# A change to a kernel

A Trainium2 kernel in Tile. Each change is traced through the code before it is run; then its result is given, and at the end why.

## The inputs

From the reference program:

~~~python
D_MODEL = 1024
BATCH = 1
SEQ = 1024
DEPTH = 1
GDN_HEADS = 4
GDN_HEAD_DIM = 128
GDN_WIDTH = GDN_HEADS * GDN_HEAD_DIM
GDN_CONV = 4
GDN_CHUNK = 64
DIL_HEADS = 8
DIL_HEAD_DIM = 64
DIL_WIDTH = DIL_HEADS * DIL_HEAD_DIM
DIL_PATTERNS = ((128, 1), (512, 4), (2048, 16))
BAND_BLOCK = 128
MIX_WIDTH = GDN_WIDTH + DIL_WIDTH
IN_COLS = 3 * GDN_WIDTH + GDN_WIDTH + 2 * GDN_HEADS + 3 * DIL_WIDTH
D_FF = 2816
FFN_CONV = 3
EPS = 1e-6
kernel_name = "hymba_gdn_dilated_convffn"
_drawn_inputs = setup_inputs
def setup_inputs(seed: int = 0) -> dict:
    key = jax.random.key(seed)
    ks = jax.random.split(key, 14)
    f32 = jnp.float32
    x = jax.random.normal(ks[0], (BATCH, SEQ, D_MODEL), f32)
    norm1_w = 1.0 + 0.02 * jax.random.normal(ks[1], (DEPTH, D_MODEL), f32)
    w_in = jax.random.normal(ks[2], (DEPTH, D_MODEL, IN_COLS), f32) * D_MODEL ** -0.5
    conv_qkv_w = jax.random.normal(ks[3], (DEPTH, GDN_CONV, 3 * GDN_WIDTH), f32) * GDN_CONV ** -0.5
    a_log = jnp.log(jax.random.uniform(ks[4], (DEPTH, GDN_HEADS), f32, 1.0, 16.0))
    dt = jnp.exp(jax.random.uniform(ks[5], (DEPTH, GDN_HEADS), f32, math.log(1e-3), math.log(1e-1)))
    dt_bias = dt + jnp.log(-jnp.expm1(-dt))
    gdn_norm_w = 1.0 + 0.02 * jax.random.normal(ks[6], (DEPTH, GDN_HEAD_DIM), f32)
    w_out = jax.random.normal(ks[7], (DEPTH, MIX_WIDTH, D_MODEL), f32) * MIX_WIDTH ** -0.5
    norm2_w = 1.0 + 0.02 * jax.random.normal(ks[8], (DEPTH, D_MODEL), f32)
    w_up = jax.random.normal(ks[9], (DEPTH, D_MODEL, 2 * D_FF), f32) * D_MODEL ** -0.5
    ffn_conv_w = jax.random.normal(ks[10], (DEPTH, FFN_CONV, 2 * D_FF), f32) * FFN_CONV ** -0.5
    w_down = jax.random.normal(ks[11], (DEPTH, D_FF, D_MODEL), f32) * D_FF ** -0.5
    final_norm_w = 1.0 + 0.02 * jax.random.normal(ks[12], (D_MODEL,), f32)
    return {"x": x, "norm1_w": norm1_w, "w_in": w_in, "conv_qkv_w": conv_qkv_w,
            "a_log": a_log, "dt_bias": dt_bias, "gdn_norm_w": gdn_norm_w, "w_out": w_out,
            "norm2_w": norm2_w, "w_up": w_up, "ffn_conv_w": ffn_conv_w, "w_down": w_down,
            "final_norm_w": final_norm_w}
def setup_inputs(seed=0):
    import zlib
    import numpy as np
    out = dict(_drawn_inputs(seed))
    spreads = {}
    factors = {'norm1_w': 3.633, 'gdn_norm_w': 6.476, 'norm2_w': 12.03, 'final_norm_w': 8.342}
    for name, (base, spread) in spreads.items():
        noise = np.random.default_rng([zlib.crc32(name.encode()), seed]).standard_normal(out[name].shape)
        drawn = base * np.exp(spread * noise) if base else spread * noise
        out[name] = __import__('jax').numpy.asarray(drawn.astype(out[name].dtype))
    for name, factor in factors.items():
        out[name] = (out[name] * factor).astype(out[name].dtype)
    return out
~~~

## The kernel

This version passes the check below. Parts that the changes do not touch are left out, as marked.

~~~python
import numpy as np
from contextlib import ExitStack
import concourse.bass as bass
import concourse.tile as tile
from concourse import mybir
F32 = mybir.dt.float32
F32R = mybir.dt.float32r
AF = mybir.ActivationFunctionType
OP = mybir.AluOpType
AX = mybir.AxisListType
PSUM = bass.MemoryType.PSUM
DRAM = bass.MemoryType.DRAM
P = 128
S = 1024
KT = 8
H = 4
NCH = 8
FT = 22
NEG = -1.0e30
APART = 0.5
KSLACK = 1.0
EPS = 1e-6
SLOTS = {"kT": 2, "kU": 2, "dv": 2, "dw": 2, "kt": 4, "uy": 5, "qa": 4, "ev": 2, "go": 2, "Xa": 7, "Xb": 9}
TURNS = {"kT*": ("kT", "kU"), "dv*": ("dv", "dw"), "X": ("Xa",) * 7 + ("Xb",) * 9}
HTAGS = ("kU", "kU", "dw", "dw", "kt", "kt", "kt", "kt", "uy", "uy", "uy", "uy", "uy", "qa", "qa", "qa", "qa",
# ... lines 26 to 28 left out
PTAGS = ("Xb",) * 9 + ("Xa",) * 2
TOKEN = "pe"
SLACK = 3.0
HOP = 0.5
ASLACK = 1.2
MSLACK = 1.5
PSLACK = 0.5
TSLACK = -1.0, -1.1
SSLACK = -1.0
URGENT = 400
VISITS = ((("a0",),), (("a1", "b0"),), (("a2", "b1"), ("c0",)), (("a3", "b2"), ("c1", "d0")),
          (("b3",), ("c2", "d1")), (("c3", "d2"),), (("d3",),))
VISITS = [[[(s[0], int(s[1])) for s in run] for run in visit] for visit in VISITS]
DENSE = ([("k", 3), ("V", 0), ("V", 1)] + [(c, h) for h in range(4) for c in "qv"]
         + [("a", p, i) for p in range(4) for i in range(2)] + [("z", h) for h in range(4)])
class Weave:
    def __init__(self):
        self.pe = 0.0
        self.free = {}
        self.ready = {}
        self.made = {}
        self.used = {}
        self.rings = {}
        self.streams = []
        self.done = set()
    def add(self, level, gen):
        self.streams.append([self.pe, level, len(self.streams), gen])
    def slot(self, tile, tag, bufs):
        ring = self.rings.setdefault(tag, [])
        name = tile.tensor.name
        self.ready[name] = self.used.get(ring[-bufs], 0.0) if len(ring) >= bufs else 0.0
        ring.append(name)
        return tile
    def slot_free(self, tag, bufs):
        ring = self.rings.get(tag, [])
        return self.used.get(ring[-bufs], 0.0) - self.pe if len(ring) >= bufs else 0.0
    def account(self, engine, us, outs, ins, lag):
        names = [a.tensor.name for a in outs + ins]
        free = max(self.free.get(engine, 0.0), self.pe)
        t = max([free] + [d.get(n, 0.0) for n in names for d in (self.ready, self.made)]) + us
        self.free[engine] = free + us
        for n in names:
            self.used[n] = max(self.used.get(n, 0.0), t + lag)
        for a in outs:
            self.ready[a.tensor.name] = t + lag
    def product(self, us, out, *ins):
        names = [a.tensor.name for a in ins] + [out.tensor.name]
        self.pe = max([self.pe] + [self.ready.get(n, 0.0) for n in names]) + us
        for n in names:
            self.used[n] = max(self.used.get(n, 0.0), self.pe + 0.25)
        self.made[out.tensor.name] = self.pe + 0.25
    def need(self, *tiles, slack=0.0):
        return max([0.0] + [self.ready.get(t.tensor.name, 0.0) for t in tiles]) - self.pe + slack
    def until(self, name):
        while name not in self.done:
            yield 0.3
    def run(self):
        idle = 0
        while self.streams:
            ready = [s for s in self.streams if s[0] <= self.pe]
            if not ready:
                self.pe = min(s[0] for s in self.streams)
                idle += 1
# ... lines 92 to 101 left out
class Engine:
    def __init__(self, wv, eng, name, fixed, per, lag=0.28, first=None):
        self.args = wv, eng, name, fixed, per, lag, first
    def __getattr__(self, op):
        wv, eng, name, fixed, per, lag, first = self.args
        def call(*a, **kw):
            aps = [x for x in a + tuple(kw.values()) if hasattr(x, "tensor")]
            acc = [kw["accum_out"]] if "accum_out" in kw else []
            n = float(np.prod(aps[0].shape[1:]))
            us = 0.3 + 0.165 * n if kw.get("op") == OP.pow else fixed + per * n
            if "func" not in kw and acc and name == "scalar" and a[2] == AF.Square:
                us += 0.15
            wv.account(name, us, aps[:1] + acc, aps[1:], lag)
            if first is None:
                return getattr(eng, op)(*a, **kw)
            with first(offset=URGENT):
                return getattr(eng, op)(*a, **kw)
        return call
def hybrid_layer(tc, I, out):
    nc = tc.nc
    wv = Weave()
# ... lines 123 to 131 left out
    cp = es.enter_context(tc.tile_pool(name="cp", bufs=1))
    wp = es.enter_context(tc.tile_pool(name="wp", bufs=1))
    lp = es.enter_context(tc.tile_pool(name="lp", bufs=1))
    sp = es.enter_context(tc.tile_pool(name="sp", bufs=1))
    pp_ = es.enter_context(tc.tile_pool(name="pp", bufs=2, space=PSUM))
    dp = es.enter_context(tc.tile_pool(name="dp", bufs=1, space=DRAM))
    def tile_(pool, shape, dt, name, tag, bufs):
        return wv.slot(pool.tile(list(shape), dt, name=name, tag=tag, bufs=bufs), tag, bufs)
    turns = {}
    def A(name, tag, dt=F32, shape=(P, 1024)):
        if tag in TURNS:
            i = turns[tag] = turns.get(tag, -1) + 1
            tag = TURNS[tag][i % len(TURNS[tag])]
        return tile_(lp, shape, dt, name, tag, SLOTS[tag])
    def X(name, dt=F32R):
        return A(name, "X", dt)
    def const(name, shape, src=None):
        t = cp.tile(list(shape), F32, name=name)
        if src is not None:
            sy.dma_start(t, src)
        return t
    order = mybir.DependencyInfo(mybir.DependencyClass.NoSync, mybir.DependencyReason.DATA)
    def after(inst, anchor, reason="keeps a slot free until it is needed"):
        tc.add_manual_dep(inst.ins, anchor.ins.name, order, reason=reason)
    def mm(dst, lhs, rhs, us, start=True, stop=True, **kw):
        tc.stamp_issue_order_token(nc.tensor.matmul(dst, lhs, rhs, start=start, stop=stop, **kw).ins, TOKEN)
        wv.product(us, dst, lhs, rhs)
    def tp(dst, src, idt=None, us=0.11):
        tc.stamp_issue_order_token(nc.tensor.transpose(dst, src, ident if idt is None else idt).ins, TOKEN)
        wv.product(us, dst, src)
    def mm3(dst, lhs, rhs, first, last, **kw):
        us = 0.2135 * rhs[0].shape[-1] / 512
        mm(dst, lhs[0], rhs[0], us, first, False, **kw)
        mm(dst, lhs[0], rhs[1], us, False, False, **kw)
        mm(dst, lhs[1], rhs[0], us, False, last, **kw)
    last = {}
    def split(src, hi, lo):
        last["whi"] = ac.activation(hi, src, AF.Copy)
        return ve.tensor_tensor(lo, src, hi.bitcast(F32), op=OP.subtract)
    def raw_weight(src, n=1024):
        st = tile_(wp, [P, n], F32, "wst", "wst", 2)
        sy.dma_start(st, src)
        return st
    def weight(src, n=1024, st=None, spare=False):
        if st is None:
            st = raw_weight(src, n)
        hi = tile_(wp, [P, n], F32R, "whi", "whi", 2)
        lo = tile_(wp, [P, n], F32R, "wlo", "wlo", 2)
        if spare:
            ac.activation(hi, st, AF.Copy)
            po_.tensor_tensor(lo, st, hi.bitcast(F32), op=OP.subtract)
        else:
            split(st, hi, lo)
        return hi, lo
    def wk_by_halves(src):
        st = raw_weight(src)
        hi = tile_(wp, [P, 1024], F32R, "whi", "whi", 2)
        lo = tile_(wp, [P, 1024], F32R, "wlo", "wlo", 2)
        for h in range(2):
            sl = half(h)
            ua.activation(hi[:, sl], st[:, sl], AF.Copy)
            uv.tensor_tensor(lo[:, sl], st[:, sl], hi[:, sl].bitcast(F32), op=OP.subtract)
        return [t.rearrange("p (k m) -> p k m", k=KT) for t in (hi, lo)]
    def wk(src, st=None):
        return [t.rearrange("p (k m) -> p k m", k=KT) for t in weight(src, st=st)]
# ... lines 197 to 202 left out
    def rsqrt(dst, src, n):
        po_.tensor_tensor(dst, src, mhalf[:, :n], op=OP.pow)
    mixer = dp.tile([8, P, S], F32, name="mixer")
    mdram = dp.tile([H, 32, 1024], F32, name="mdram")
    gdram = dp.tile([NCH * H, P], F32, name="gdram")
    xdram = dp.tile([H, 32, 1024], F32, name="xdram")
    xtdram = dp.tile([H, 32, 1024], F32, name="xtdram")
    apark = dp.tile([4, 2, P, S], F32, name="apark")
    vpark = dp.tile([S, 512], F32, name="vpark")
    qpark = dp.tile([H, P, S], F32, name="qpark")
    atpark = dp.tile([H, P, S], F32, name="atpark")
    ddram = dp.tile([7, 8, P], F32, name="ddram")
    ndram = dp.tile([S], F32, name="ndram")
    odram = dp.tile([H, 32, 4 * S], F32, name="odram")
    xpark = dp.tile([KT, P, S], F32, name="xpark")
    upark = dp.tile([FT, P, S], F32, name="upark")
    def bank(tag, name="ps"):
        return tile_(pp_, (P, 512), F32, name, tag, 2)
    def next_bank(tag, *tiles, slack=0.0):
        while max(wv.need(*tiles), wv.slot_free(tag, 2)) + slack > 1e-3:
            yield max(wv.need(*tiles), wv.slot_free(tag, 2)) + slack
        return bank(tag)
    def half(i):
        return slice(i * 512, i * 512 + 512)
    def v8(t):
        return t.rearrange("p (c t) -> p c t", c=NCH)
# ... lines 229 to 233 left out
    def split_x(xt, k, sl):
        hi, lo = xs[k]
        inst = ua.activation(hi[:, sl], xt[:, sl], AF.Copy, scale=n1[:, k:k + 1])
        if k == 0:
            after(inst, his[0] if sl.start else whis[0], "in the order of arrival")
        if k == 1:
            after(inst, whis[1], "the weights come first")
        his[k:] = [inst]
        lo_of[0] = uv.scalar_tensor_tensor(lo[:, sl], xt[:, sl], n1[:, k:k + 1], hi[:, sl].bitcast(F32), op0=OP.mult,
                                           op1=OP.subtract)
    def split_first(src, hi, lo):
        whis.append(ua.activation(hi, src, AF.Copy))
        if len(whis) == 3:
            after(whis[2], his[1], "in the order of arrival")
        return uv.tensor_tensor(lo, src, hi.bitcast(F32), op=OP.subtract)
    his, los, lo_of, sqs, whis = [], [], [None], [], []
    def square(k, hi, lo):
        sq = A("sq", "qa")
        late = "the products wait for the splits first"
        after(ac.activation(sq, xts[k], AF.Square), hi, late)
        sqs.append(sq)
        if k == 1:
            after(ve.tensor_tensor(acc, sqs[0], sq, op=OP.add), lo, late)
        elif k > 1:
            after(ve.tensor_tensor(acc, acc, sq, op=OP.add), lo, late)
    for k in range(KT):
        xt = A("xt", ("kT*", "dv*")[k % 2])
        xts.append(xt)
        if k % 2 == 0:
            wst = tile_(wp, [P, 2, 384], F32, "wst", "wst", 2) if k < 4 else A("wst", "ev", shape=(P, 2, 384))
            whi, wlo = [A(nm, "uy", F32R, (P, 2, 384)) if k < 4 else A(nm, "kt", F32R, (P, 2, 384))
                        for nm in ("whi", "wlo")]
            wk0.append((whi, wlo))
        xs.append((X("xhi"), X("xlo")))
        if k == 0:
            sy.dma_start(wst[:, 0, :], I["w0"][0, :, 0])
# ... lines 270 to 276 left out
        else:
# ... lines 278 to 286 left out
            split_x(xt, k, slice(0, S))
        los.append(lo_of[0])
        if k > 1:
            square(k - 2, his[k], los[k])
# ... lines 291 to 338 left out
        yield wv.need(acc, slack=11.0)
# ... lines 340 to 357 left out
    beta = sp.tile([P, NCH, H], F32, name="beta")
    gc = sp.tile([P, NCH, H], F32, name="gc")
    ngam = sp.tile([P, NCH, H], F32, name="ngam")
    ngc = sp.tile([P, NCH, H], F32, name="ngc")
    def gates():
# ... lines 363 to 370 left out
        yield wv.need(barow, slack=2.0)
        pt = yield from next_bank("atr", barow)
        for c in range(NCH):
            mm(pt[:, c * 8:(c + 1) * 8], barow[:, c * P:(c + 1) * P], sel, 0.215)
            if c % 2:
                yield APART
        yield from wv.until("rst")
        ba = sp.tile([P, NCH, 8], F32, name="ba")
        ve.tensor_tensor(ba, pt[:, :64].rearrange("p (c j) -> p c j", c=NCH),
# ... lines 380 to 383 left out
        zt = sp.tile([P, NCH, H], F32, name="zt")
        ve.tensor_tensor(zt, ba[:, :, H:], dtb[:, None, :].to_broadcast([P, NCH, H]), op=OP.add)
        az = sp.tile([P, NCH, H], F32, name="az")
# ... lines 387 to 390 left out
        ea = sp.tile([P, H], F32, name="ea")
        ac.activation(ea, alog, AF.Exp)
        g = sp.tile([P, NCH, H], F32, name="g")
# ... lines 394 to 407 left out
    def scaled(pair, name, by_class=False, tag="ev", t=None, hs=(0, 1)):
        if t is None:
            t = A(name, tag)
        for h in hs:
            sl = half(h)
            if by_class:
                ve.tensor_tensor(t[:, sl].rearrange("p (n c u) -> p n u c", n=4, c=4),
                                        pair[h].rearrange("p (n u c) -> p n u c", n=4, c=4),
                                        rstdB[:, sl].rearrange("p (n u c) -> p n u c", n=4, c=4), op=OP.mult)
            else:
                ve.tensor_tensor(t[:, sl], pair[h], rstdB[:, sl], op=OP.mult)
        return t
    klast = []
    kends = {}
    def conv_silu(xr, j, name, tag):
# ... lines 423 to 432 left out
        th = ac.activation(xr, y, AF.Tanh, scale=0.5)
        klast.append(ve.scalar_tensor_tensor(y, xr, 1.0, y, op0=OP.add, op1=OP.mult))
        kends[j - 4] = th, klast[-1]
        return y
    def silu2(xr, name):
        y = A(name, "ev")
        ac.activation(y, xr, AF.Tanh, scale=0.5)
        ve.scalar_tensor_tensor(y, y, 1.0, xr, op0=OP.add, op1=OP.mult)
        return y
    def small(name, bufs=2):
        return tile_(sp, (P, NCH), F32, name, name, bufs)
    G = [dict() for _ in range(H)]
    T = {}
    gated = {}
    def first_keys():
        xr = [scaled(pst[2 * h:2 * h + 2], "xr", tag=("ev", "ev", "qa")[h]) for h in range(3)]
        for h in range(3):
            T["k", h] = conv_silu(xr[h], 4 + h, "kT", "kT*")
            wv.add(3, kprep(h))
            yield wv.need(T["k", h])
    def dense():
        yield from wv.until("first")
        yield from wv.until("norms")
        wv.add(2, first_keys())
        srcs, tiles = [], 0
        for col in DENSE:
            if col[0] == "V":
                srcs += [I["wv"][j] for j in range(4)]
            else:
                srcs.append(I["wi"][tiles])
                tiles += 1
        place = [0]
        raw = [raw_weight(srcs[0])]
        nxt = [weight(None, st=raw.pop())]
        raw.append(raw_weight(srcs[1]))
        def take():
            w = nxt.pop()
            i = place[0] = place[0] + 1
            if i < len(srcs):
                nxt.append(weight(None, st=raw.pop(), spare=i >= 17))
            if i + 1 < len(srcs):
                raw.append(raw_weight(srcs[i + 1]))
            return w
        def values_by_token(g):
# ... lines 477 to 493 left out
        for i, col in enumerate(DENSE):
# ... lines 495 to 498 left out
            if kind == "z":
                yield from wv.until(("o", h))
            w = [t.rearrange("p (k m) -> p k m", k=KT) for t in take()]
            pair = []
            for hh in range(2):
                pt = bank("hf")
                yield wv.need(pt, *w)
                for k in range(KT):
                    mm3(pt, [t[:, k, :] for t in w], [t[:, half(hh)] for t in xs[k]], k == 0, k == KT - 1)
                    yield 0.0
                pair.append(pt)
                if hh == 0:
                    xr = A("aqkv" if kind == "a" else "xr", "go" if kind == "k" else "ev")
# ... lines 512 to 531 left out
    def tokens(src, dst, scale=None, ss=None):
        for hh in range(2):
            pt = yield from next_bank("atr", src)
            for c in range(4):
                i = 4 * hh + c
                tp(pt[:, c * P:(c + 1) * P], src[:, i * P:(i + 1) * P])
            if dst is not None and scale is None:
                ua.activation(dst[:, half(hh)], pt, AF.Copy)
            for c in range(4):
                i = 4 * hh + c
                if scale is not None:
                    ua.activation(dst[:, i * P:(i + 1) * P], pt[:, c * P:(c + 1) * P], AF.Copy,
                                         scale=scale[:, i:i + 1])
                if ss is not None:
                    sq = tile_(sp, [P, P], F32, "sq", ("osq", "w2", "w3", "r2", "r3", "w1", "r1", "w0")[i], 1)
                    ua.activation(sq, pt[:, c * P:(c + 1) * P], AF.Square, accum_out=ss[:, i:i + 1])
        return dst
    def kprep(h):
        d = G[h]
        kT = T["k", h]
        yield from wv.until("gates")
        yield wv.need(gc)
        dec = A("dec", ("dv", "dw")[h % 2])
# ... lines 555 to 562 left out
        def decays():
            for c in range(NCH):
                inst = ac.activation(v8(dec)[:, c, :], v8(dec)[:, c, :], AF.Exp, bias=ngc[:, c, h:h + 1])
                after(inst, kends[h][0], late)
                if h:
                    after(inst, last["whi"], "products wait for the weights first")
# ... lines 569 to 575 left out
        yield wv.need(kT, slack=SLACK + 1.5 * (h == 0))
# ... lines 577 to 602 left out
        d.update(kT=kT, dec=dec, ge=ge, nk=nk, bp=bp, ke=ke, um=um)
# ... lines 604 to 606 left out
    def qprep(h, qT):
        d = G[h]
        yield from wv.until(("k", h))
        yield wv.need(qT, slack=SLACK)
        ssq = small("ssq")
# ... lines 612 to 615 left out
        at = A("at", "qa", shape=(P, NCH, P))
# ... lines 617 to 631 left out
    def vprep(h, vT):
        yield from wv.until(("q", h))
        yield wv.need(vT, slack=SLACK)
        G[h]["vtok"] = yield from tokens(vT, A("vtok", ("dv", "dw")[h % 2]), G[h]["nk"])
        wv.done.add(("v", h))
# ... lines 637 to 658 left out
    def merges(anchor):
        yield wv.need(xdram)
        yts = [G[h].pop("um") for h in range(H)]
        x64 = []
        for pair in range(2):
# ... lines 664 to 671 left out
                xtd = xtdram[2 * pair + e].rearrange("(c r) (j i) -> r j c i", r=4, j=32)
                for r in range(4):
                    b = slice(32 * r, 32 * r + 32)
                    sy.dma_start(yts[2 * pair + e][b, :, b], xtd[r])
        halves = [(slice(64 * p, 64 * p + 32), slice(64 * p + 32, 64 * p + 64)) for p in range(2)]
        lo, up = slice(0, 64), slice(64, 128)
        w1, w2 = {}, {}
        def v3(b, n):
            return b[:, :NCH * n].rearrange("p (c j) -> p c j", c=NCH)
        def step_a(h, c, o):
            for a, b in halves:
                mm(o[b, c, :], yts[h][a, c, b], x64[h][a, c, 0:32], 0.016)
        def step_b(h, c, o):
            for a, b in halves:
                mm(o[a, c, :], w1[h][b, c, :], yts[h][b, c, b], 0.016)
            b = halves[0][1]
            mm(o[b, c, :], yts[h][b, c, b], w1[h][b, c, :], 0.016)
        def step_c(h, c, o):
            mm(o[up, c, :], yts[h][lo, c, up], x64[h][lo, c, :], 0.076)
        def step_d(h, c, o):
            mm(o[lo, c, :], w2[h][up, c, :], yts[h][up, c, up], 0.076)
        def move_a(h, o):
            w = w1[h] = tile_(sp, [P, NCH, 32], F32, "w1", "t2", 2)
            ac.activation(w[halves[0][1]], o[halves[0][1]], AF.Copy)
            ve.tensor_copy(w[halves[1][1]], o[halves[1][1]])
        def move_b(h, o):
            for a, b in halves:
                ac.activation(yts[h][a, :, b], o[a], AF.Copy, scale=-1.0)
            ve.tensor_scalar(x64[h][32:64, :, 0:32], o[32:64], -1.0, None, op0=OP.mult)
        def move_c(h, o):
            w = w2[h] = tile_(sp, [P, NCH, 64], F32, "w2", "t2", 2)
            ac.activation(w[up], o[up], AF.Copy)
        def move_d(h, o):
            ve.tensor_scalar(yts[h][lo, :, up], o[lo], -1.0, None, op0=OP.mult)
            G[h]["yt"] = yts[h]
            wv.done.add(("m", h))
        parts = {"a": (step_a, move_a, 32, "asc"), "b": (step_b, move_b, 32, "ch"),
                 "c": (step_c, move_c, 64, "asc"), "d": (step_d, move_d, 64, "ch")}
        reads = {"a": lambda h: (yts[h], x64[h]), "b": lambda h: (w1[h], yts[h]),
                 "c": lambda h: (yts[h], x64[h]), "d": lambda h: (w2[h], yts[h])}
        for visit in VISITS:
            for run in visit:
                for p, h in run:
                    while wv.need(*reads[p](h)) + (p != "a") * MSLACK > 1e-3:
                        yield wv.need(*reads[p](h)) + (p != "a") * MSLACK
            for run in visit:
                outs = [v3(bank(parts[p][3]), parts[p][2]) for p, h in run]
                for c in range(NCH):
                    for (p, h), o in zip(run, outs):
                        parts[p][0](h, c, o)
                for (p, h), o in zip(run, outs):
                    parts[p][1](h, o)
            yield 0.05
    def chain_load(h, s):
        t = A("qat", "go" if s == 1 and h < 2 else "qa", shape=(P, 2, 512))
        sy.dma_start(t[:, 0, :], qpark[h][:, half(s)])
        sy.dma_start(t[:, 1, :], atpark[h][:, half(s)])
        return t
    ct = []
    def chain(h):
        for i in range(H):
            yield from wv.until(("m", i))
            yield from wv.until(("v", i))
        d = G[h]
        kT, ktok, vtok, yt, ge, rq, gq, ke = [d[n] for n in ("kT", "ktok", "vtok", "yt", "ge", "rq", "gq", "ke")]
        if not ct:
            ct.append(A("ct", "uy", shape=(P, 8, P)))
        sts = ct[0][:, 2 * h:2 * h + 2, :]
        qa = chain_load(h, 0)
        ps = bank(("asc", "ch")[h // 2])
        ms = small("ms", 4)
        tg = str(h)
        st = None
        for c in range(NCH):
            cs = slice(c * P, (c + 1) * P)
            if c == 2 and h < 2:
                qb = chain_load(h, 1)
            if c == 3 and h >= 2:
                yield from wv.until(("c", h - 2, 3))
                qb = chain_load(h, 1)
            if c == 4:
                qa = qb
            qT, at = [qa[:, i, (c % 4) * P:(c % 4 + 1) * P] for i in range(2)]
            if c == 0:
                r = vtok[:, cs]
                yield wv.need(ps, vtok, yt)
            else:
                yield wv.need(ps, st, slack=HOP)
                mm(ps[:, 0:P], kT[:, cs], st, 0.215)
                r = tile_(sp, [P, P], F32, "r", "r" + tg, 1)
                uv.scalar_tensor_tensor(r, ps[:, 0:P], ngam[:, c, h:h + 1], vtok[:, cs], op0=OP.mult, op1=OP.add)
                yield wv.need(r, slack=HOP)
            mm(ps[:, P:2 * P], yt[:, c, :], r, 0.215)
            w = tile_(sp, [P, P], F32, "w", "w" + tg, 1)
            if c < NCH - 1:
                wke = tile_(sp, [P, P], F32, "wke", "r" + tg, 1)
                uv.tensor_scalar(wke, ps[:, P:2 * P], ke[:, c:c + 1], None, op0=OP.mult)
            ua.activation(w, ps[:, P:2 * P], AF.Copy)
            if c < NCH - 1:
                yield wv.need(wke, slack=HOP)
                mm(ps[:, 2 * P:3 * P], ktok[:, cs], wke, 0.215)
                sn = sts[:, c % 2, :]
                if c == 0:
                    uv.tensor_copy(sn, ps[:, 2 * P:3 * P])
                else:
                    uv.scalar_tensor_tensor(sn, st, ge[:, c:c + 1], ps[:, 2 * P:3 * P], op0=OP.mult, op1=OP.add)
            yield wv.need(w, qa, slack=HOP)
            po = yield from next_bank("atr")
            if c:
                mm(po[:, P:2 * P], qT, st, 0.215)
            mm(po[:, :P], at, w, 0.215)
            ua.activation(vtok[:, cs], po[:, :P], AF.Copy, scale=rq[:, c:c + 1])
            if c:
                uv.scalar_tensor_tensor(vtok[:, cs], po[:, P:2 * P], gq[:, c:c + 1], vtok[:, cs], op0=OP.mult,
                                        op1=OP.add)
            if c < NCH - 1:
                st = sn
            osq = tile_(sp, [P, P], F32, "osq", "osq", 1)
            ua.activation(osq, vtok[:, cs], AF.Square, accum_out=ms[:, c:c + 1])
            wv.done.add(("c", h, c))
        ve.tensor_scalar(ms, ms, 1.0 / 128, EPS, op0=OP.mult, op1=OP.add)
        rsqrt(ms, ms, NCH)
        po_.tensor_tensor(v8(vtok), v8(vtok), ms[:, :, None].to_broadcast([P, NCH, P]), op=OP.mult)
        wv.add(1, finish(h, vtok))
    def finish(h, osb):
        yield wv.need(osb)
        for hh in range(2):
            ot = tile_(sp, [P, 512], F32, "ot", "t2", 2)
            for c in range(4):
                ve.transpose(ot[:, c * P:c * P + P], osb[:, (4 * hh + c) * P:(4 * hh + c + 1) * P])
            to = odram[h].rearrange("j (f b i) -> b j f i", f=32, b=4)[:, :, 16 * hh:16 * hh + 16]
            for b in range(4):
                sq.dma_start(to[b], ot[32 * b:32 * b + 32].rearrange("p (f i) -> p f i", i=32))
        wv.done.add(("o", h))
    def by_block(t):
        return t.rearrange("p (n c u) -> p n c u", n=NCH, c=4)
    def att_load(pi):
        qT, kT = [A(nm, "uy") for nm in ("qT", "kT")]
        for i, t in enumerate((qT, kT)):
            sy.dma_start(t, apark[pi, i])
        vn, vc = A("vn", "kt"), A("vc", "kt")
        cols = slice(pi * P, (pi + 1) * P)
        by_class = vpark.rearrange("(n u c) d -> c u n d", n=NCH, c=4)
        for c in range(4):
            sy.dma_start(v8(vn)[32 * c:32 * c + 32], by_class[c][:, :, cols])
        rows = vpark.rearrange("(b p c) d -> b p c d", b=2, c=4)
        for b in range(2):
            sy.dma_start(vc.rearrange("p (b c d) -> p b c d", b=2, c=4)[:, b], rows[b][:, :, cols])
        return qT, kT, vn, vc
    HALVES = (slice(0, 64), slice(64, 128))
    def attention():
        for h in range(2):
            yield from wv.until(("c", h, NCH - 1))
        mk = A("mk", "go", shape=(P, 448))
        sy.dma_start(mk, I["mk"])
        dns = [tile_(sp, [P, 32], F32, "dn", f"dn{i}", 1) for i in range(2)]
        for t in dns:
            po_.memset(t, 1.0)
        for h in range(H):
            yield from wv.until(("o", h))
        for g in range(2):
            yield from wv.until(("V", g))
        yield from wv.until(("a", 0, 1))
        cur = att_load(0)
        def scores(pair, slack):
            for it, tag in zip(pair, ("asc", "atr")):
                n = it["n"]
                it["k0"] = max(n - 1, 0) * P
                it["near"] = (n + 1) * P - it["k0"]
                it["far"] = max(n - 1, 0) * 32
                it["wd"] = it["far"] + it["near"]
                it["ps"] = [bank(tag) for _ in range(2)]
            yield wv.need(*pair[0]["ps"], slack=slack)
            yield wv.need(pair[0]["q"], pair[0]["k"])
            for it in pair:
                n, k0, far, wd = it["n"], it["k0"], it["far"], it["wd"]
                for e, er in enumerate(HALVES):
                    mm(it["ps"][e][:, far:wd], it["q"][er, n * P:(n + 1) * P], it["k"][er, k0:k0 + wd - far],
                       0.00085 * (wd - far))
            for it in pair:
                n, far = it["n"], it["far"]
                for c in range(4 if far else 0):
                    o = slice(32 * c, 32 * c + 32)
                    for e, er in enumerate(HALVES):
                        mm(it["ps"][e][o, :far].rearrange("p (n u) -> p n u", u=32),
                           it["q"][er, n * P + 32 * c:n * P + 32 * c + 32], by_block(it["k"])[er, :far // 32, c, :],
                           0.00022 * far, tile_position=(64 * e, 32 * c))
                softmax(it)
        def softmax(it):
            pss, wd = it.pop("ps"), it["wd"]
            sm = it["sm"] = A("sm", "dv*", shape=(P, 2, 512))
            mx = tile_(sp, [P, 4], F32, "mx", "mx", 4)
            mn, den = mx[:, :2], mx[:, 2:]
            for e in range(2):
                uv.tensor_tensor_reduce(out=sm[:, e, :wd], in0=pss[e][:, :wd], in1=mk[:, 448 - wd:], scale=-0.125,
                                        scalar=-NEG, op0=OP.add, op1=OP.min, accum_out=mn[:, e:e + 1])
            for e in range(2):
                ua.activation(sm[:, e, :wd], sm[:, e, :wd], AF.Exp, bias=mn[:, e:e + 1], scale=-1.0,
                              accum_out=den[:, e:e + 1])
            it["den"] = den
        def ready_to_turn(pair):
            return max(wv.need(it["sm"], slack=t) for it, t in zip(pair, TSLACK))
        def turn(pair):
            pts = A("pt", "dv*", shape=(P, 2, 2, 256))
            for b, (it, tag) in enumerate(zip(pair, ("asc", "atr"))):
                sm, near, far, u, den = it["sm"], it["near"], it["far"], it["u"], it["den"]
                nn, nf = near // P, -(-far // P)
                pt = it["pt"] = pts[:, b]
                pps = [bank(tag) for _ in range(2)]
                pvs = [pp.rearrange("p (e i t) -> p e i t", e=2, t=64) for pp in pps]
                for e in range(2):
                    for i in range(nn + nf):
                        o = far + i * P if i < nn else (i - nn) * P
                        for pv, rr in zip(pvs, HALVES):
                            tp(pv[:, e, i, :], sm[rr, e, o:o + P], ident[rr, rr], 0.055)
                copies = uv.tensor_copy, lambda dst, src: ua.activation(dst, src, AF.Copy)
                for pv, rr, copy in zip(pvs, HALVES, copies):
                    copy(pt.rearrange("p e (i t) -> p e i t", t=P)[:, :, :nn, rr], pv[:, :, :nn, :])
                    for i in range(nf):
                        rows = min(it["far"] - i * P, P)
                        copy(it["pb"][i][:rows, :, u, rr], pv[:rows, :, nn + i, :])
                g = it["g"]
                if g["n"] < 7:
                    uv.reciprocal(dns[g["n"] % 2][:, 2 * u:2 * u + 2], den)
                    continue
                rd = it["rd"] = tile_(sp, [P, P], F32, "rd", ("r0", "r1", "w0", "w1")[u], 1)
                uv.reciprocal(den, den)
                po_.tensor_copy(rd.rearrange("p (e d) -> p e d", e=2), den[:, :, None].to_broadcast([P, 2, 64]))
            g = pair[0]["g"]
            if g["n"] < 7 and pair[1]["u"] == 3:
                dt = tile_(sp, [P, 32], F32, "dt", "dt", 2)
                ve.transpose(dt, dns[g["n"] % 2])
                to = ddram[g["n"]]
                for b in range(4):
                    sq.dma_start(to[:, 32 * b:32 * b + 32], dt[32 * b:32 * b + 8, :])
                rT = g["rT"] = tile_(sp, [P, 512], F32, "rT", "t2", 2)
                for e, er in enumerate(HALVES):
                    src = to.rearrange("(u e) t -> e u t", e=2)[e]
                    sq.dma_start(rT[er].rearrange("p (u t) -> p u t", u=4),
                                 bass.AP(tensor=src.tensor, offset=src.offset, ap=[[0, 64]] + list(src.ap)))
        def spread(pair):
            g = pair[0]["g"]
            if g["n"] < 7:
                return
            yield wv.need(g["rb"], *[it["rd"] for it in pair])
            for it in pair:
                tp(g["rb"][:, it["u"] * P:(it["u"] + 1) * P], it["rd"])
            if pair[1]["u"] == 3:
                g["rT"] = tile_(sp, [P, 512], F32, "rT", "t2", 2)
                ac.activation(g["rT"], g["rb"], AF.Copy)
        def values(pair):
            po = pair[0]["g"]["po"]
            yield wv.need(po, pair[0]["pt"], slack=-PSLACK)
            for it in pair:
                u = it["u"]
                for i in range(it["near"] // P):
                    for e, er in enumerate(HALVES):
                        mm(po[er, u * P:(u + 1) * P], v8(it["vn"])[:, it["k0"] // P + i, er],
                           it["pt"][:, e, i * P:(i + 1) * P], 0.11, u == 0 and i == 0, False, skip_group_check=True)
        def merge_classes(g):
            vcv = g["vc"].rearrange("p (b c d) -> p b c d", b=2, c=4)
            po, hh = g["po"], g["hh"]
            yield wv.need(*g["pb"], slack=-PSLACK)
            parts = (((0, 128, 0), (1, 64, 2)) if hh else ((0, 64, 2),))
            for b, rows, u in parts:
                for c in range(4):
                    for e, er in enumerate(HALVES):
                        mm(po[er].rearrange("p (u t) -> p u t", u=4)[:, u:, 32 * c:32 * c + 32],
                           vcv[:rows, b, c, er], g["pb"][b][:rows, e, u:, 32 * c:32 * c + 32], 0.11 - 0.028 * u,
                           False, c == 3 and b == hh, skip_group_check=True)
        def give(g):
            po, hh = g["po"], g["hh"]
            oT = tile_(sp, [P, 512], F32, "oT", "t2", 2)
            by = [t.rearrange("p (n c u) -> p n c u", n=4, c=4) for t in (po, g["rT"])]
            ve.tensor_tensor(oT.rearrange("p (n u c) -> p n c u", n=4, c=4), *by, op=OP.mult)
            if g["pi"] < 3 or hh == 0:
                sy.dma_start(mixer[4 + g["pi"]][:, half(hh)], oT)
            else:
                last["oT"] = oT
            if hh == 1:
                wv.done.add(("o", 4 + g["pi"]))
        pipe = [None, None]
        def advance(pair):
            older, newer = pipe
            if newer is not None:
                yield ready_to_turn(newer)
            if older is not None:
                g = older[0]["g"]
                if older[0]["u"] == 0:
                    g.update(po=bank("ch"))
                    if g["n"] == 7:
                        g.update(rb=bank("ch"))
                yield from spread(older)
            if newer is not None:
                turn(newer)
            if older is not None:
                yield from values(older)
                if older[1]["u"] == 3:
                    yield from merge_classes(g)
                    give(g)
            if pair is not None:
                yield from scores(pair, 0.3 if older is None else SSLACK)
            pipe[:] = newer, pair
        for pi in range(4):
            q, k, vn, vc = cur
            for hh in range(2):
                if hh == 1 and pi < 3:
                    yield from wv.until(("a", pi + 1, 1))
                    cur = att_load(pi + 1)
                pb = [A("pb", "qa", shape=(P, 2, 4, P)) for _ in range(1 + hh)]
                if pi == 3 and hh == 1:
                    wv.done.add("last group")
                for rows, b in (((slice(96, 128), 0), (slice(32, 64), 1)) if hh else ((slice(32, 64), 0),)):
                    po_.memset(pb[b][rows, :, 0 if b < hh else 2, :], 0.0)
                g = dict(pb=pb, hh=hh, pi=pi, vc=vc, n=2 * pi + hh)
                for u in (0, 2):
                    yield from advance([dict(n=4 * hh + i, u=i, q=q, k=k, vn=vn, pb=pb, g=g)
                                        for i in (u, u + 1)])
        for _ in range(2):
            yield from advance(None)
        wv.done.add("attention")
    ots = {}
    x1 = {}
    MORDER = (0, 4, 1, 5, 2, 6, 3, 7)
    def load_residual(m):
        x1[m] = A("x1", "kT")
        sy.dma_start(x1[m], I["xT"][m * P:(m + 1) * P, :])
    def mixer_splits():
        yield from wv.until("dense")
        load_residual(MORDER[0])
        load_residual(MORDER[1])
        wv.done.add("residual")
        for i in range(8):
            yield from wv.until(("o", i))
            ots[i] = (X("ohi"), X("olo"))
            if i < H:
                split(gated[i], *ots[i])
            else:
                src = A("ot", "ev")
                for h in range(2):
                    sl = half(h)
                    if i < 7 or h == 0:
                        sy.dma_start(src[:, sl], mixer[i][:, sl])
                    split(src[:, sl] if i < 7 or h == 0 else last["oT"], *[t[:, sl] for t in ots[i]])
            yield wv.need(*ots[i])
            wv.done.add(("ot", i))
    fcw = tile_(sp, (P, 2 * FT, 3), F32, "fcw", "fcw", 1)
    sy.dma_start(fcw, I["fcw"])
    n2 = const("n2", [P, KT], I["n2"])
    fw = const("fw", [P, KT], I["fw"])
    def out_proj():
        yield from wv.until("dense")
        ws = [wk(I["wo"][m]) for m in MORDER[:2]]
        yield from wv.until("last group")
        yield from wv.until("residual")
        pts = {}
        todo = [(k, j) for k in range(8) for j in range(2)]
        while todo:
            now = [a for a in todo if ("ot", a[0]) in wv.done and (a[1] == 0 or "attention" in wv.done)]
            if not now:
                yield 0.3
                continue
            k, j = now[0]
            todo.remove(now[0])
            m, w = MORDER[j], ws[j]
            if m not in pts:
                pts[m] = [bank(("hf", "ch")[j]) for _ in range(2)]
            for h in range(2):
                yield wv.need(pts[m][h], *w, *ots[k])
                mm3(pts[m][h], [t[:, k, :] for t in w], [t[:, half(h)] for t in ots[k]], k == 0, k == 7)
        for j, m in enumerate(MORDER):
            w = ws.pop(0)
            for h in range(2):
                if j > 1:
                    pt = bank("hf")
                    yield wv.need(pt, *w)
                    for k in range(8):
                        mm3(pt, [t[:, k, :] for t in w], [t[:, half(h)] for t in ots[k]], k == 0, k == 7)
                        yield 0.0
                else:
                    pt = pts[m][h]
                ve.tensor_tensor(x1[m][:, half(h)], x1[m][:, half(h)], pt, op=OP.add)
            if j + 2 < 8:
                ws.append((wk_by_halves if j == 0 else wk)(I["wo"][MORDER[j + 2]]))
                load_residual(MORDER[j + 2])
            elif j == 6:
                up_first()
                wv.done.add("last weights")
            residual(m)
        wv.done.add("proj")
    hb = {}
    B = {n: [None] * 4 for n in ("B11", "B21", "B22", "T1", "T2", "T3", "T4")}
    hcount = [0]
    def block(name, tag):
        t = A(name, tag, F32R, (P, 2, 512))
        return t[:, 0, :], t[:, 1, :]
    def hblock(name, i):
        b = B[name][i] = block(name, HTAGS[hcount[0]])
        hcount[0] += 1
        return b
    def split_block(b, src):
        return [ac.activation(b[0], src, AF.Copy),
                ve.tensor_tensor(b[1], src, b[0].bitcast(F32), op=OP.subtract)]
    def residual(m):
        sy.dma_start(xpark[m], x1[m])
        t = hb[m] = A("hb", "dv")
        for h in range(2):
            ac.activation(t[:, half(h)], x1[m][:, half(h)], AF.Copy, scale=n2[:, m:m + 1])
        i = m % 4
        if m < 4:
            split_block(hblock("B11", i), t[:, half(0)])
            t1 = tile_(sp, [P, 512], F32, "t1s", "t2", 2)
            ve.tensor_tensor(t1, t[:, half(1)], t[:, half(0)], op=OP.subtract)
            split_block(hblock("T1", i), t1)
        else:
            (b11, b12), (b21, b22) = [[x[:, half(h)] for h in range(2)] for x in (hb[i], t)]
            ve.tensor_tensor(b12, b22, b12, op=OP.subtract)
            ve.tensor_tensor(b11, b12, b11, op=OP.add)
            split_block(hblock("T2", i), b11)
            split_block(hblock("B21", i), b21)
            split_block(hblock("T3", i), b12)
            ve.tensor_tensor(b21, b21, b11, op=OP.subtract)
            split_block(hblock("T4", i), b21)
            split_block(hblock("B22", i), b22)
        for h in range(2):
# ... lines 1097 to 1115 left out
    W = {}
    raws = {}
    def load_up(n):
        raws[n] = []
        for gu in range(2):
            t = tile_(wp, [P, 1024], F32, "wst", "wst" if gu == 0 or n == 0 else "whi", 2)
            sy.dma_start(t, I["wu"][n, gu])
            raws[n].append(t)
    def up_weights(n, names):
        g, u = raws[n]
# ... lines 1126 to 1128 left out
        def combine(dst, a, b, op):
            made.append(ve.tensor_tensor(dst, a, b, op=op))
        if "A11" in names:
            if n == 0:
# ... lines 1133 to 1158 left out
    def up_first():
        load_up(0)
        up_weights(0, ("A11", "S1"))
    PRODUCTS = {"P1": ("A11", "B11"), "P2": ("A12", "B21"), "P3": ("S4", "B22"), "P4": ("A22", "T4"),
                "P5": ("S1", "T1"), "P6": ("S2", "T2"), "P7": ("S3", "T3")}
    def up_product(n, name, pt, first=True, last=True, ks=range(4)):
        wn, hn = PRODUCTS[name]
        w = W[n][wn]
        for k in ks:
            yield wv.need(pt, w[0], w[1], *B[hn][k][:2])
            mm3(pt, [t[:, k * P:(k + 1) * P] for t in w[:2]], B[hn][k][:2], first and k == 0, last and k == 3,
                skip_group_check=True)
    def up(n, before):
# ... lines 1172 to 1175 left out
        ac.activation(p1, pa, AF.Copy)
        if before is not None:
            yield from before()
        pc = bank("ch", "pc")
        if before is None:
            yield from up_product(n, "P5", pc, True, False)
            pd = bank("hf", "pd")
# ... lines 1183 to 1185 left out
        last["u2"] = ac.activation(u2, pa, AF.Copy)
        if before is None:
            rms2_power()
        else:
            yield from up_product(n, "P5", pc, True, False)
        yield from up_product(n, "P7", pa, False, False)
        if before is None:
            yield from up_product(n, "P2", pd, False, ks=(3,))
        else:
# ... lines 1195 to 1202 left out
        def rest():
            yield from up_product(n, "P3", pc, False)
            ve.tensor_tensor(xg[:, half(1)], u2, pc, op=OP.add)
            del W[n]
            up_tail(n, xg, xu)
        ve.tensor_tensor(xu, xu, rstdB, op=OP.mult)
        last["rest"] = rest
    def up_tail(n, xg, xu):
        ys = []
        for gu, xr in ((1, xu), (0, xg)):
# ... lines 1213 to 1217 left out
            for d in (1, 2):
                ve.scalar_tensor_tensor(y[:, d:], xr[:, :S - d], fcw[:, j, 2 - d:3 - d], y[:, d:],
                                               op0=OP.mult, op1=OP.add)
            ys.append(y)
        yu, yg = ys
        ac.activation(yg, yg, AF.Silu)
        ve.tensor_tensor(yg, yg, yu, op=OP.mult)
        sy.dma_start(upark[n], yg)
    UORDER = ("A11", "S1", "S2", "S3", "A12", "S4", "A22")
    def mlp_up():
        yield from wv.until("last weights")
        yield from wv.until("proj")
        up_weights(0, ("A12", "S2", "A22", "S3", "S4"))
        rest = None
# ... lines 1232 to 1241 left out
    HT = FT // 2
# ... lines 1243 to 1246 left out
    LAST = 5
    wcount = [0]
    def wd_tile(name="wd"):
        wcount[0] += 1
        return tile_(wp, [P, 2, 512], F32, name, ("wst", "whi", "wlo")[wcount[0] % 3], 2)
    def raw_tile(src):
        t = wd_tile()
        sy.dma_start(t, src)
        return t
    def wd_rows(j, mg):
        v = I["wd"].rearrange("(e j p) c -> j p e c", e=2, p=P)
        return v[j, :, :, mg * 512:mg * 512 + 512]
    def acts(name, tag, j, hh):
        t = A(name, tag, shape=(P, 2, 512))
        sy.dma_start(t, upark.rearrange("(e j) p t -> j p e t", e=2)[j, :, :, half(hh)])
        return t
    def split_pair(src):
        hi, lo = [], []
        for d in (hi, lo):
            d.append(A("pr", PTAGS[pcount[0] % len(PTAGS)], F32R, (P, 2, 512)))
            pcount[0] += 1
        made = split_block((hi[0], lo[0]), src)
        highs.append(made[0])
        lows.append(made[1])
        return [(hi[0][:, i, :], lo[0][:, i, :]) for i in range(2)]
    def split_one(src, tag=None):
        if tag is None:
            tag = PTAGS[pcount[0] % len(PTAGS)]
            pcount[0] += 1
        t = A("pr", tag, F32R, (P, 2, 512))
        b = t[:, 0, :], t[:, 1, :]
        lows.append(split_block(b, src)[1])
        return b
    highs, lows, added = [], [], []
    def behind(inst, n):
        after(inst, added[n], "the banks of the stage are added first")
# ... lines 1283 to 1328 left out
    def load_x1(mg, hh):
        for m in range(4 * mg, 4 * mg + 4):
            if not hh:
                x1h[m] = A("x1h", ("kT", "kT", "dv", "dv", "Xa", "Xa", "Xa", "Xa")[m])
            sy.dma_start(x1h[m][:, half(hh)], xpark[m][:, half(hh)])
    def down(pd, i, op, sl, first, last_):
        (whi, wlo), (hhi, hlo) = op
        c = slice(i * P, (i + 1) * P)
        mm3(pd[:, sl], (whi[:, c], wlo[:, c]), (hhi[:, sl], hlo[:, sl]), first, last_, skip_group_check=True)
    def part(m, hh, sl):
        return slice(512 * hh + sl.start, 512 * hh + sl.stop)
    def add_to(pd, m, hh, sl):
        x = x1h[m][:, part(m, hh, sl)]
        added.append(ve.tensor_tensor(x, x, pd[:, sl], op=OP.add))
        return added[-1]
    def complete(m, hh, sl, apart=False):
        sp_ = part(m, hh, sl)
        x = x1h[m][:, sp_]
        sq = tile_(sp, [P, 512], F32, "sq3", "t2", 2)
        ac.activation(sq[:, sl] if m else rstdB[:, sp_], x, AF.Square)
        if apart:
            return sq
        if m:
            ve.tensor_tensor(rstdB[:, sp_], rstdB[:, sp_], sq[:, sl], op=OP.add)
    def mean_of(hh, sl, tag, more=None):
        n_ = (sl.stop - sl.start) // P
        ss = bank(tag)
        for src, o in ((rstdB, 512 * hh + sl.start), (more, sl.start)):
            if src is not None:
                for c in range(n_):
                    mm(ss[:, c:c + 1], src[:, o + c * P:o + c * P + P], ones[:, :1], 0.215,
                       src is rstdB and (c == 0 or more is None), src is more or more is None, skip_group_check=True)
        rs = tile_(sp, [P, 4], F32, "rs3", "rs3", 2)
        uv.tensor_scalar(rs[:, :n_], ss[:, :n_], 1.0 / 1024, EPS, op0=OP.mult, op1=OP.add)
        rsqrt(rs[:, :n_], rs[:, :n_], n_)
        return rs
    def turned(rs, sl, tag):
        pb = bank(tag)
        for c in range((sl.stop - sl.start) // P):
            tp(pb[:, c * P:(c + 1) * P], rs[:, c:c + 1].to_broadcast([P, P]))
        return pb
    def scale_out(hh, sl, pb, ms=range(8), queues=(sy,), anchor=None):
        for m in ms:
            x = x1h[m][:, part(m, hh, sl)]
            inst = ve.scalar_tensor_tensor(x, x, fw[:, m:m + 1], pb[:, :sl.stop - sl.start], op0=OP.mult, op1=OP.mult)
            if anchor is not None:
                after(inst, anchor, "the sums of the last banks go first")
            queues[m % len(queues)].dma_start(out[m * P:(m + 1) * P, part(m, hh, sl)], x)
    def final_norm(hh, sl, tags, between=None):
        rs = mean_of(hh, sl, tags[0])
        if between is not None:
            between()
        scale_out(hh, sl, turned(rs, sl, tags[1]))
    STEPS = [(s_, j) for s_ in range(4) for j in range(HT)]
    XLOADS = {6: (0, 0), 12: (1, 0), 14: (0, 1), 16: (1, 1)}
    ADDS = (((0, 0), (0, 0)), ((0, 1), (1, 1)), ((1, 1), (0, 1)))
    def mlp_down():
        yield from wv.until("up")
        whole = slice(0, 512)
        pa = [bank(t, "dw") for t in ("asc", "atr") for _ in range(2)]
# ... lines 1389 to 1413 left out
        def last_product(i, sl):
            for j in range(HT - LAST, HT):
                down(pa[i], i, ops[3, j][0], sl, False, j == HT - 1)
            total = add_to(pa[i], 4 + i, 0, sl)
            return total, complete(4 + i, 0, sl, sl.start > 0 and i == 3)
# ... lines 1419 to 1449 left out
    def tile_of(c):
        return w[:, c:c + 128].reshape(8, 128, 128).transpose(1, 0, 2).reshape(128, 1024)
# ... lines 1452 to 1454 left out
    wv = w[:, 3080:3592].reshape(4, 2, 128, 512).transpose(0, 2, 1, 3).reshape(4, 128, 1024)
# ... lines 1456 to 1484 left out
def kernel(**inputs):
    import concourse.bacc as bacc
    from concourse.bass_utils import run_bass_kernel_spmd
    arrays = host_inputs(inputs)
    nc = bacc.Bacc("TRN2", target_bir_lowering=False, num_devices=1)
    I = {n: nc.dram_tensor(f"in_{n}", a.shape, mybir.dt.from_np(a.dtype), kind="ExternalInput").ap()
         for n, a in arrays.items()}
    out = nc.dram_tensor("out_xT", (1024, S), F32, kind="ExternalOutput").ap()
    with tile.TileContext(nc, schedule_with_timeline_sim=True) as tc:
        hybrid_layer(tc, I, out)
    r = run_bass_kernel_spmd(nc, [{f"in_{n}": a for n, a in arrays.items()}], core_ids=[0])
    return np.ascontiguousarray(r.results[0]["out_xT"].T).reshape(1, S, 1024)
~~~

## The check

Each version is built for the chip and then run in the instruction-level simulator with its race detector on. The run must end, and the outputs must be finite and agree with the reference within bounds. A version can fail by a data race, a semaphore race, a deadlock, NaN or inf, wrong values, a read of memory that it has not written, or a refusal by the build. The simulator fills memory that was never written with NaN and refuses most reads of bytes that still belong to an earlier tile. Tile gives a tile its slot at its first write; tiles of one tag take their slots in the order in which the code first writes them, while other ready work may be reordered; a deadlock over slots is found when the kernel is built.

## Change 1, to the kernel above

~~~diff
--- before.py
+++ after.py
@@ -794,8 +794,11 @@
         po_.tensor_tensor(v8(vtok), v8(vtok), ms[:, :, None].to_broadcast([P, NCH, P]), op=OP.mult)
         wv.add(1, finish(h, vtok))
     def finish(h, osb):
+        for i in (2, 3):
+            yield from wv.until(("c", i, NCH - 1))
         yield wv.need(osb)
         for hh in range(2):
+            yield 0.3
             ot = tile_(sp, [P, 512], F32, "ot", "t2", 2)
             for c in range(4):
                 ve.transpose(ot[:, c * P:c * P + P], osb[:, (4 * hh + c) * P:(4 * hh + c + 1) * P])
@@ -951,6 +954,7 @@
             if hh == 1:
                 wv.done.add(("o", 4 + g["pi"]))
         pipe = [None, None]
+        ungiven = []
         def advance(pair):
             older, newer = pipe
             if newer is not None:
@@ -964,11 +968,16 @@
                 yield from spread(older)
             if newer is not None:
                 turn(newer)
+            while ungiven:
+                give(ungiven.pop())
             if older is not None:
                 yield from values(older)
                 if older[1]["u"] == 3:
                     yield from merge_classes(g)
-                    give(g)
+                    if g["n"] < 6:
+                        ungiven.append(g)
+                    else:
+                        give(g)
             if pair is not None:
                 yield from scores(pair, 0.3 if older is None else SSLACK)
             pipe[:] = newer, pair
~~~

### Trace

1. Hunks in the diff's order.
   - `finish`: waits on `("c", 2, 7)` and `("c", 3, 7)`, plus a `yield 0.3` before each `ot` (pool `sp`, tag `t2`, 2 slots).
   - `pipe`: a new Python list `ungiven`.
   - `advance`, after `turn(newer)`: pops and gives the stored groups. This touches `oT` (tag `t2`), `rT` (tag `t2`), `po` (PSUM tag `ch`, 2 slots) and the `mixer` DMA.
   - `advance`, after `merge_classes(g)`: groups with `n < 6` are stored, while 6 and 7 are still given at once.

2. Can the waits in `finish` stall the emission? The marks come from `wv.done.add(("c", h, c))` in `chain`. Chains 2 and 3 wait for `("m", i)`, `("v", i)` and, at c == 3, `("c", h - 2, 3)`. Chains 0 and 1 add that mark at their fourth trip, long before `wv.add(1, finish(h, vtok))`. None of these needs `("o", h)`, so the printed generators form no cycle here.

3. Does the `yield 0.3` let `ot` tiles of several heads interleave badly on `t2`? Each trip emits its four `ve.transpose` calls and its four `sq.dma_start` calls without another yield. An `ot` is therefore fully written and fully read in one uninterrupted run, and a later `ot` waits only for those DMAs. Attention passes `wv.until(("o", h))` for all four heads before its first `rT`, so no `ot` falls between attention's `t2` tiles.

4. Calls of `advance`, with group n having pairs a (u = 0, 1) and b (u = 2, 3). `pipe` becomes `newer, pair` at the end of each call.
   - Call 1: pair 0a, nothing older or newer.
   - Call 2: newer 0a, pair 0b.
   - Call 3: older 0a, newer 0b, pair 1a.
   - Call 4: older 0b, newer 1a, pair 1b.
   - Call 5: older 1a, newer 1b, pair 2a.

5. PSUM under the delay. In call 5 `g.update(po=bank("ch"))` names group 1's `po` before group 0 is given. Tag `ch` has two slots and `po` of group 0 holds one. The first write to the new `po` is in `values(older)`, after the give. Two live tiles fit two slots, so `ch` closes. The read `po` was completed by `merge_classes` in call 4, so its contents are present.

6. Now the `t2` order. `turn(newer)` allocates only when `g["n"] < 7 and pair[1]["u"] == 3`: `rT = g["rT"] = tile_(sp, [P, 512], F32, "rT", "t2", 2)`, written by the two `sq.dma_start` calls. Call 3 turns 0b, so `rT` of group 0 is first written there. Call 4 turns 1a, which makes no `rT`; group 0 goes into `ungiven` because 0 < 6. Call 5 turns 1b and first writes `rT` of group 1. Only then does `while ungiven: give(ungiven.pop())` run, whose `oT = tile_(sp, [P, 512], F32, "oT", "t2", 2)` is the next tile of the tag.

7. Is a slot free for that `oT`? Tag `t2` has two slots, and the order of first writes is rT0, rT1, oT0.
   - rT0 is released after its last reader. That reader is `ve.tensor_tensor(oT..., *by, op=OP.mult)`, with `by` built from `(po, g["rT"])`: the very instruction that writes oT0.
   - rT1 is released after the give of group 1, emitted in call 7, whose `oT` follows oT0 on the same tag.
   So the multiply needs a slot that only its own completion, or that of a later give, can free.

8. Could reordering save it? Tiles of one tag are first written in code order, so oT0 cannot overtake rT1. If rT1 took any earlier slot, such as an `ot` slot, it would still be one of the two, with rT0 in the other. The unmodified order shows the contrast: call 4's give came before call 5's `turn`, so the order was rT0, oT0, rT1, and rT1 could wait for the multiply that frees rT0.

9. Could another `t2` user on the same tag shift the count? The printed users `ot`, `w1`, `w2`, `t1s`, `sq3` can only take slots, not add any. Both slots belong to the two live `rT` tiles regardless. The tag's count of 2 is fixed in each printed call.

10. Remaining places. `n < 6` leaves group 6 and the last group given at once, so `last["oT"]` is still set before attention ends. Group 5's stored give runs when 6b is turned, with rT6 allocated just before: the same pattern as step 7. The delay of `("o", 4 + pi)` only postpones the mixer splits. The operands of the multiply are unchanged and legal for VectorE: one PSUM input and one SBUF input.

11. The forecast is a deadlock over `t2`. It is first met at group 0's `oT`, on every schedule, since the multiply holds rT0 while waiting for a slot and rT1 holds the other. Tile should find it while building. The `finish` hunk and the `ch` banks carry no fault seen in the printed lines.

Verdict before the run: it deadlocks (chance of passing: 3 in 100).

### Result

The version deadlocked.

~~~text
DeadlockException: Deadlock detected!
Tile x1_5252 (needed by I-5253, InstDMACopy from kernel.py::116) is waiting for a slot of tag 'kT' of pool 'lp' (bufs=2); all of that tag's slots are held by og_4758, og_5181.
Tile whi_4082 (needed by I-4084, InstActivation from kernel.py::116) is waiting for a slot of tag 'whi' (without tag= or offset=, a tile's tag is its name) of pool 'wp' (bufs=2); all of that tag's slots are held by whi_3309, whi_3644.
Tile oT_3724 (needed by I-3725, InstTensorTensor from kernel.py::116) is waiting for a slot of tag 't2' of pool 'sp' (bufs=2); all of that tag's slots are held by rT_3489, rT_3721.
Tile wst_4321 (needed by I-4322, InstDMACopy from kernel.py::116) is waiting for a slot of tag 'wst' (without tag= or offset=, a tile's tag is its name) of pool 'wp' (bufs=2); all of that tag's slots are held by wst_3648, wst_4086.
Tile pb_4339 (needed by I-4341, InstMemset from kernel.py::116) is waiting for a slot of tag 'qa' of pool 'lp' (bufs=4); all of that tag's slots are held by pb_3637, pb_3859, pb_3860, pb_4075.
Tile vn_4331 (needed by I-4333, InstDMACopy from kernel.py::116) is waiting for a slot of tag 'kt' of pool 'lp' (bufs=4); all of that tag's slots are held by vc_3417, vc_3852, vn_3416, vn_3851.
Tile ps_3878 (needed by I-3930, InstMatmult from kernel.py::157) is waiting for a slot of tag 'ch' of pool 'pp' (bufs=2); all of that tag's slots are held by ps_3443, ps_3663.
If the tiles on a line above must be live at the same time, raise bufs= for their tag or give some of them another tag.
  line 1502, in kernel: with tile.TileContext(nc, schedule_with_timeline_sim=True) as tc:
~~~

## Trying a fix

Steps 6 and 7 found it: `oT_3724` waits for tag `t2` of pool `sp`, whose 2 slots `rT_3489` and `rT_3721` hold. The stored give must precede the next `rT`; moving the `while` above `turn(newer)` supplies that without more SBUF. The other lines are likely consequences.

~~~diff
--- before.py
+++ after.py
@@ -967,8 +967,8 @@
                         g.update(rb=bank("ch"))
                 yield from spread(older)
+            while ungiven:
+                give(ungiven.pop())
             if newer is not None:
                 turn(newer)
-            while ungiven:
-                give(ungiven.pop())
             if older is not None:
                 yield from values(older)
~~~

The give of groups 0 to 5 stays postponed to the following call, past the next scores, but `t2` is again first written as rT0, oT0, rT1. rT0 and oT0 fit two slots, and rT1 waits only for the multiply that frees rT0. `ch` still holds at most two live banks. The SBUF total is unchanged. The remaining risk is a fault in the later `finish` hunk or in left-out lines, which the deadlock could have hidden. Chance of passing: 90 in 100.

The patched version passed the check.

The run confirms that the slot cycle on `t2` is gone; the patched version was not run on a chip. The patch cures the fault for the check. It keeps the give one call late but gives up emitting the `turn` ahead of it. A separate tag for `oT` is another place to mend, if SBUF has room. The `finish` hunk, which the try calls later, is the first hunk of the diff; it passed only together with the rest and is not proven alone.

## Why change 1 failed

The deciding rule comes with the check: tiles of one tag are first written in the order in which the code writes them. So `oT` cannot overtake an `rT` placed before it. Before the change, `give(g)` directly followed `merge_classes(g)`, ahead of the next call's `turn(newer)`, so each `oT` was written before the next group's `rT`.

On a chip. The build stops while the instructions are being ordered, so no program exists and nothing reaches a chip.

The trace in hindsight. The trace's forecast was right, and steps 6 and 7 decided it. Step 10's extension to group 5 recounts correctly: that group is stored in call 14, and call 15 turns 6b and makes rT6 before the give. Step 2 rested partly on left-out generators. The patched version keeps the `finish` waits and passes, so in it they do not stall. It also shows that the check accepts a give delayed by one call, once the give comes before the next `rT`.

To carry over. When a consumer that allocates its output from a tag is moved later, list the first writes of that tag in the new order and check that, when the output needs its slot, the tag's slots are not all held by tiles that only the consumer itself or an instruction waiting behind it can free.
